# A change to a kernel

A Trainium2 kernel in Tile. Each change is traced through the code before it is run; then its result is given, and at the end why.

## The inputs

From the reference program:

~~~python
D_MODEL = 2048
BATCH = 1
SEQ = 256
DEPTH = 1
DEC_BATCH = 8
DEC_SEQ = 4
PAST_LEN = 1024
PAGE_SIZE = 128
MIX_DIM = D_MODEL
CONV_DIM = MIX_DIM // 2
ATTN_DIM = MIX_DIM - CONV_DIM
HEAD_DIM = 128
N_HEADS = ATTN_DIM // HEAD_DIM
CONV_W = 3
D_FF = 256 * ((8 * D_MODEL // 3 + 255) // 256)
PLE_DIM = 256
Q_BLOCK = 128
N_IN = 3 * CONV_DIM + 3 * ATTN_DIM + N_HEADS
EPS = 1e-6
SCALE = HEAD_DIM ** -0.5
kernel_name = "hymba_fox_shortconv_macaron_step"
_drawn_inputs = setup_inputs
def setup_inputs(seed: int = 0) -> dict:
    key = jax.random.key(seed)
    ks = jax.random.split(key, 32)
    n_pages = PAST_LEN // PAGE_SIZE
    n_used = DEC_BATCH * n_pages
    n_pool = n_used + max(1, n_used // 4)
    nrm = jax.random.normal
    f32 = jnp.float32
    page_table = jax.random.permutation(ks[0], n_pool)[:n_used].reshape(DEC_BATCH, n_pages).astype(jnp.int32)
    def gain(k, n):
        return 1.0 + 0.05 * nrm(k, (DEPTH, n), f32)
    return {
        "x_prompt": nrm(ks[1], (BATCH, SEQ, D_MODEL), f32),
        "x_sample": nrm(ks[2], (DEC_BATCH, DEC_SEQ, D_MODEL), f32),
        "p_prompt": nrm(ks[3], (DEPTH, BATCH, SEQ, PLE_DIM), f32),
        "p_sample": nrm(ks[4], (DEPTH, DEC_BATCH, DEC_SEQ, PLE_DIM), f32),
        "cache_k": nrm(ks[5], (DEPTH, n_pool, PAGE_SIZE, N_HEADS, HEAD_DIM), f32),
        "cache_v": nrm(ks[6], (DEPTH, n_pool, PAGE_SIZE, N_HEADS, HEAD_DIM), f32),
        "cache_logf": jax.nn.log_sigmoid(2.0 + nrm(ks[7], (DEPTH, n_pool, PAGE_SIZE, N_HEADS), f32)),
        "state_conv": nrm(ks[8], (DEPTH, DEC_BATCH, CONV_W - 1, CONV_DIM), f32),
        "page_table": page_table,
        "norm_ffn1": gain(ks[9], D_MODEL),
        "w_ffn1_gate": nrm(ks[10], (DEPTH, D_MODEL, D_FF), f32) * D_MODEL ** -0.5,
        "w_ffn1_up": nrm(ks[11], (DEPTH, D_MODEL, D_FF), f32) * D_MODEL ** -0.5,
        "w_ffn1_down": nrm(ks[12], (DEPTH, D_FF, D_MODEL), f32) * D_FF ** -0.5,
        "norm_mix": gain(ks[13], D_MODEL),
        "w_in": nrm(ks[14], (DEPTH, D_MODEL, N_IN), f32) * D_MODEL ** -0.5,
        "b_f": 2.0 + 0.5 * nrm(ks[15], (DEPTH, N_HEADS), f32),
        "conv_w": nrm(ks[16], (DEPTH, CONV_W, CONV_DIM), f32) * CONV_W ** -0.5,
        "norm_conv_out": gain(ks[17], CONV_DIM),
        "norm_attn_out": gain(ks[18], ATTN_DIM),
        "w_out": nrm(ks[19], (DEPTH, MIX_DIM, D_MODEL), f32) * MIX_DIM ** -0.5,
        "norm_ffn2": gain(ks[20], D_MODEL),
        "w_ffn2_gate": nrm(ks[21], (DEPTH, D_MODEL, D_FF), f32) * D_MODEL ** -0.5,
        "w_ffn2_up": nrm(ks[22], (DEPTH, D_MODEL, D_FF), f32) * D_MODEL ** -0.5,
        "w_ffn2_down": nrm(ks[23], (DEPTH, D_FF, D_MODEL), f32) * D_FF ** -0.5,
        "norm_ple": gain(ks[24], D_MODEL),
        "w_ple_gate": nrm(ks[25], (DEPTH, D_MODEL, D_MODEL), f32) * D_MODEL ** -0.5,
        "w_ple_proj": nrm(ks[26], (DEPTH, PLE_DIM, D_MODEL), f32) * PLE_DIM ** -0.5,
        "norm_final": 1.0 + 0.05 * nrm(ks[27], (D_MODEL,), f32),
    }
def setup_inputs(seed=0):
    import zlib
    import numpy as np
    out = dict(_drawn_inputs(seed))
    spreads = {}
    factors = {'norm_ffn2': 4.126, 'norm_ple': 8.0}
    for name, (base, spread) in spreads.items():
        noise = np.random.default_rng([zlib.crc32(name.encode()), seed]).standard_normal(out[name].shape)
        drawn = base * np.exp(spread * noise) if base else spread * noise
        out[name] = __import__('jax').numpy.asarray(drawn.astype(out[name].dtype))
    for name, factor in factors.items():
        out[name] = (out[name] * factor).astype(out[name].dtype)
    return out
~~~

## The kernel

This version passes the check below. Parts that the changes do not touch are left out, as marked.

~~~python
from contextlib import ExitStack
import numpy as np
import concourse.bass as bass
import concourse.tile as tile
from concourse import mybir
F32 = mybir.dt.float32
F32R = mybir.dt.float32r
I32 = mybir.dt.int32
AF = mybir.ActivationFunctionType
ALU = mybir.AluOpType
AX = mybir.AxisListType
PSUM = bass.MemoryType.PSUM
DRAM = bass.MemoryType.DRAM
P = 128
D = 2048
KT = D // P
SEQ = 256
DB = 8
DT = 4
NS = DB * DT
NT = SEQ + NS
DFF = 5632
NH = 8
CB = 8
PAGES = 8
# ... lines 26 to 32 left out
CONST_COLS = {}
def constants():
    rows = np.arange(P)
    b, h, t = rows // 32, rows % 32 // 4, rows % 4
    parts = []
    def put(name, a):
# ... lines 39 to 41 left out
        at = sum(x.shape[1] for x in parts)
        CONST_COLS[name] = (a.shape[0], at, at + a.shape[1])
        parts.append(full)
    put("ident", np.eye(P))
    put("mean", np.full((P, P), 1.0 / D))
    put("meancol", np.full((P, 1), 1.0 / D))
    put("iota", rows[:, None])
    put("headmask", h[:, None] == np.arange(NH)[None])
    put("tri", np.where(np.arange(P)[None] <= rows[:, None], 0.0, NEG))
# ... lines 51 to 61 left out
def build(nc, tc, ctx, A, O):
    def pool(name, bufs=1, to=ctx, **k):
        return to.enter_context(tc.tile_pool(name=name, bufs=bufs, reuse_waits="tile", **k))
    v, s, g, pe, sy = nc.vector, nc.scalar, nc.gpsimd, nc.tensor, nc.sync
    cst = pool("cst")
    xp = pool("xp")
    rawp = pool("rawp", RAW)
    wsp = pool("wsp", HALVES)
    drp = pool("drp", space=DRAM)
    ps = pool("ps", 1, space=PSUM)
    def bank(tag, bufs):
# ... lines 73 to 100 stand in the diff
    bf = cst.tile([NH, 1], F32, name="bf")
    wf = cst.tile([P, KT, NH], F32, name="wf")
    pidx = cst.tile([64, 1], I32, name="pidx")
    ptb = cst.tile([P, 64], I32, name="ptb")
    idx = cst.tile([P, 64], I32, name="idx")
    def small_loads():
        g.dma_start(bf, A["b_f"].rearrange("(h o) -> h o", o=1))
        g.dma_start(wf, A["w_in"][:, 6144:6152].rearrange("(k p) c -> p k c", p=P))
        g.dma_start(pidx, A["page_table"].rearrange("b (g o) -> (b g) o", o=1))
        g.dma_start(ptb, A["page_table"].rearrange("b g -> (b g)").partition_broadcast(P))
        v.tensor_scalar(idx, ptb, float(P), const("iota"), ALU.mult, ALU.add)
    rs = cst.tile([P, NT], F32, name="rs")
    acc = cst.tile([P, NT], F32, name="acc")
    acc2 = cst.tile([P, NT], F32, name="acc2")
    nt0 = cst.tile([P, NT], F32, name="nt0")
    nt1 = cst.tile([P, NT], F32, name="nt1")
    def rsqrt(out, var, t0, t1, times=1.0):
        v.tensor_scalar(t0, var, times, EPS, ALU.mult, ALU.add)
        s.activation(t1, t0, AF.Sqrt)
# ... lines 120 to 124 left out
    def norm_scale(out, squares, width):
        m = ktbank()
        pe.matmul(m[:, :NT], const("mean"), squares, start=True, stop=True)
        rsqrt(out, m[:, :NT], nt0, nt1, float(D // width))
    def split(hi, lo, x, gcol):
        s.activation(hi, x, AF.Copy, scale=gcol)
        v.scalar_tensor_tensor(lo, x, gcol, hi.bitcast(F32), ALU.mult, ALU.subtract)
    X = {}
# ... lines 133 to 141 stand in the diff
        else:
            sq = work.tile([P, NT], F32, name="sq", tag="sq", bufs=2)
            s.activation(sq, h[:, k, :], AF.Square)
# ... lines 145 to 151 stand in the diff
            if it["kind"] == "w":
                t = rawp.tile([P, it["nk"], 256], F32, name="wraw", tag="raw")
                sy.dma_start(t, it["src"].rearrange("(k p) c -> p k c", p=P))
            else:
                t = rawp.tile([P, NH * P], F32, name="page", tag="raw")
                g.indirect_dma_start(out=t, out_offset=None, in_=it["src"],
                                     in_offset=bass.IndirectOffsetOnAxis(ap=idx[:, it["j"]:it["j"] + 1], axis=0))
            it["tile"] = t
            state["loaded"] += 1
    halves = []
    def split_upto(n):
        while state["split"] < min(n, len(halves)):
            it, j = halves[state["split"]]
# ... lines 165 to 167 left out
            hi = wsp.tile([P, 2, 256], F32R, name="whi", tag="whi")
            lo = wsp.tile([P, 2, 256], F32R, name="wlo", tag="wlo")
            s.activation(hi, x, AF.Copy)
            v.tensor_tensor(lo, x, hi.bitcast(F32), ALU.subtract)
            it["parts"][j] = (hi, lo)
            state["split"] += 1
    def weight(src, k0, nk, c0):
        return dict(kind="w", src=src[k0 * P:(k0 + nk) * P, c0:c0 + 256], nk=nk, parts={})
    def page(src, j):
        return dict(kind="p", src=src, j=j)
    def pair(src, c0, kts, act, evac, k_of=lambda k: k):
        st = {}
        out = []
        chunks = [kts[i:i + 4] for i in range(0, len(kts), 4)]
        for ci, ks in enumerate(chunks):
            it = weight(src, ks[0], len(ks), c0)
            def fn(ci=ci, ks=ks, it=it):
                if ci == 0:
# ... lines 186 to 192 stand in the diff
                        w = slice(b * P, b * P + P)
                        xh, xl = act(k_of(k))
                        f = ci == 0 and j == 0
                        l = last and j == len(ks) - 1
                        pe.matmul(o, hi[:, j % 2, w], xh, start=f, stop=False)
                        pe.matmul(o, hi[:, j % 2, w], xl, start=False, stop=False)
                        pe.matmul(o, lo[:, j % 2, w], xh, start=False, stop=l)
                    if last:
                        evac(b, o)
                state["halves_used"] += len(ks) // 2
            out.append(([it], fn))
        return out
    def run_steps():
        for its, _ in steps:
            items.extend(its)
            for it in its:
                if it["kind"] == "w":
                    halves.extend((it, j) for j in range(0, it["nk"], 2))
        for its, fn in steps:
            load_upto(state["used"] + RAW)
            fn()
# ... lines 214 to 219 stand in the diff
        npairs = DFF // 256
        groups = [range(0, 2)] + [range(p, p + 4) for p in range(2, npairs, 4)]
        H = {}
        for gi, grp in enumerate(groups):
            def start():
                H["hi"] = work().tile([P, 8, NT], F32R, name="hh", tag="hh", bufs=2)
                H["lo"] = work().tile([P, 8, NT], F32R, name="hl", tag="hl", bufs=2)
            do(start)
            for pi, pr in enumerate(grp):
                sg = {}
                def gate(b, o, sg=sg):
                    w = work()
                    t = w.tile([P, NT], F32, name="tg", tag="tg", bufs=2)
                    v.tensor_tensor(t, o, rs, ALU.mult)
                    u = w.tile([P, NT], F32, name="sg", tag="sg", bufs=2)
                    s.activation(u, t, AF.Silu)
                    r = w.tile([P, NT], F32, name="sr", tag="sr", bufs=3)
                    g.tensor_tensor(r, u, rs, ALU.mult)
                    sg[b] = r
                def up(b, o, sg=sg, pi=pi):
                    t = work().tile([P, NT], F32, name="hd", tag="hd", bufs=2)
                    v.tensor_tensor(t, o, sg[b], ALU.mult)
                    k = 2 * pi + b
                    s.activation(H["hi"][:, k, :], t, AF.Copy)
                    v.tensor_tensor(H["lo"][:, k, :], t, H["hi"][:, k, :].bitcast(F32), ALU.subtract)
                steps.extend(pair(wg, pr * 256, list(range(KT)), xact, gate))
                steps.extend(pair(wu, pr * 256, list(range(KT)), xact, up))
# ... lines 247 to 249 left out
            for ob in range(KT // 2):
                def down(b, o, ob=ob, lastg=lastg):
                    k = 2 * ob + b
                    v.scalar_tensor_tensor(h[:, k, :], o, 0.5, h[:, k, :], ALU.mult, ALU.add)
                    if lastg:
                        if k == 0:
                            new_x()
# ... lines 257 to 278 stand in the diff
            t = ktbank()
            pe.transpose(t[:, 0:P], xa[:, 0, w], ident)
# ... lines 281 to 300 stand in the diff
        s.activation(wfh, wf, AF.Copy)
        v.tensor_tensor(wfl, wf, wfh.bitcast(F32), ALU.subtract)
        wh = fp.tile([P, KT, P], F32R, name="wh")
# ... lines 304 to 309 stand in the diff
            pe.matmul(fps[:, :NT], wh[:, k, :], xh, start=k == 0, stop=False)
            pe.matmul(fps[:, :NT], wh[:, k, :], xl, start=False, stop=False)
            pe.matmul(fps[:, :NT], wl[:, k, :], xh, start=False, stop=k == KT - 1)
        def t8(name):
            return fp.tile([NH, NT], F32, name=name)
        z, a, e, u, L, m = (t8(n) for n in ("fz", "fa", "fe", "fu", "fL", "fm"))
        v.tensor_tensor(z, fps[:NH, :NT], rs[:NH, :], ALU.mult)
        v.tensor_scalar(z, z, bf, None, ALU.add)
        v.scalar_tensor_tensor(a, z, -1.0, z, ALU.mult, ALU.max)
        s.activation(e, a, AF.Exp, scale=-1.0)
# ... lines 320 to 329 left out
        FT = fp.tile([NH, SEQ], F32, name="FT")
        ones = fp.tile([64, SEQ], F32, name="ones64")
        v.memset(ones, 1.0)
        v.tensor_tensor_scan(FT, ones[:NH, :], lf[:, :SEQ], 0.0, ALU.mult, ALU.add)
        sy.dma_start(FP, FT)
        np_ = ktbank()
        nat = cst.tile([P, 40], F32, name="nat")
# ... lines 337 to 375 left out
        for gi in range(2):
# ... lines 377 to 384 left out
    def qk_evac(dst, base, scale, name):
        def fn(i):
            def evac(b, o):
                hh = 2 * i + b
                t = ttile(base + hh, F32, name)
                if scale is None:
                    v.tensor_tensor(t, o, rs, ALU.mult)
                else:
                    v.scalar_tensor_tensor(t, o, scale, rs, ALU.mult, ALU.mult)
                dst[hh] = t
            return evac
        return fn
    def natural(dst_prompt, dst_sample, src):
        t = ktbank()
        pe.transpose(t[:, 0:P], src[:, 0:P], ident)
        pe.transpose(t[:, P:2 * P], src[:, P:2 * P], ident)
        pe.transpose(t[:NS, 2 * P:3 * P], src[:, SEQ:], ident)
        v.tensor_copy(dst_prompt, t[:, :2 * P].rearrange("p (j c) -> p j c", c=P))
        v.tensor_copy(dst_sample, t[:NS, 2 * P:3 * P])
    def k_out(i):
        kp = W["kp"][0]
        kn = kp.tile([P, 2, 256], F32, name="kn", tag="kn", bufs=2)
        ks = kp.tile([NS, 256], F32, name="kns", tag="kns", bufs=2)
        for b in range(2):
            natural(kn[:, :, b * P:b * P + P], ks[:, b * P:b * P + P], k_[2 * i + b])
        c = slice(i * 256, i * 256 + 256)
        g.dma_start(O["k_prompt"][:, c].rearrange("(j p) c -> p j c", p=P), kn)
        g.dma_start(O["k_sample"][:, c], ks)
    def v_evac(i):
        def evac(b, o):
# ... lines 415 to 426 stand in the diff
        for b in range(4):
            t = W["tq"][0].tile([P, NH, 32], F32, name=f"qp{gi}{b}", tag=f"t{24 + 4 * gi + b}")
            g.memset(t, 0.0)
            M["qp"][gi, b] = t
        for hh in range(NH):
            for b in range(4):
                v.tensor_copy(M["qp"][gi, b][:, hh, 4 * hh:4 * hh + 4],
                              q[hh][:, SEQ + 16 * gi + 4 * b:SEQ + 16 * gi + 4 * b + 4])
    def fb_load(gi):
        t = W["mix"][0].tile([P, 9 * P], F32, name=f"Fb{gi}", tag="fb", bufs=1)
        g.dma_start(t[:, :PAGES * P], bass.AP(tensor=FS.tensor, offset=FS.offset + gi * 4 * NH * PAGES * P,
                                              ap=[[PAGES * P, 32], [0, 4], [1, PAGES * P]]))
        M["Fb"] = t
        M["s", gi] = W["mix"][0].tile([P, PAGES * P + NS], F32, name=f"s{gi}", tag="s", bufs=2)
    def k_round(gi, r):
# ... lines 442 to 448 stand in the diff
                kT = W["kp"][0].tile([P, 512], F32, name="kT", tag="kT", bufs=3)
                if hh % 2:
# ... lines 451 to 459 stand in the diff
    def new_scores(gi):
        sc = bank("sc", 1)
        for hh in range(NH):
            for b in range(4):
                pe.matmul(sc[32 * b:32 * b + 32, :NS], M["qp"][gi, b][:, hh, :], k_[hh][:, SEQ:],
                          start=hh == 0, stop=hh == NH - 1, tile_position=(0, 32 * b))
        v.scalar_tensor_tensor(M["s", gi][:, PAGES * P:], sc[:, :NS], M["Fq"][gi], M["newbias"][gi], ALU.add, ALU.add)
    def softmax(gi):
        mx = W["mix"][0]
        x = M["s", gi]
        nm = mx.tile([P, 1], F32, name=f"nm{gi}")
        sm = mx.tile([P, 1], F32, name=f"sm{gi}")
        v.tensor_reduce(nm, x, AX.X, ALU.max, negate=True)
        s.activation(x, x, AF.Exp, bias=nm, accum_out=sm)
        ri = mx.tile([P, 1], F32, name=f"ri{gi}")
        v.reciprocal(ri, sm)
        M["hm", gi] = mx.tile([P, NH], F32, name=f"hm{gi}")
        v.tensor_scalar(M["hm", gi], const("headmask"), ri, None, ALU.mult)
    def probs_t(gi):
        pt = W["mix"][0].tile([P, 9 * P], F32, name=f"PT{gi}", tag="fb", bufs=1)
        x = M["s", gi]
        for j in range(2):
            t = ktbank()
            for i in range(4):
                c = (4 * j + i) * P
                pe.transpose(t[:, i * P:i * P + P], x[:, c:c + P], ident)
            v.tensor_copy(pt[:, j * 512:j * 512 + 512], t)
        t = ktbank()
        pe.transpose(t[:NS, :P], x[:, PAGES * P:], ident)
        v.tensor_copy(pt[:NS, 8 * P:], t[:NS, :P])
        M["PT", gi] = pt
    def v_round(gi, r):
        its = [page(A["cache_v"], (4 * gi + b) * PAGES + r) for b in range(4)]
        def fn():
            if r == 0:
                probs_t(gi)
                M["va", gi] = [bank("va", 2), bank("va", 2)]
            for e in range(2):
                for b in range(4):
                    pe.matmul(M["va", gi][e][32 * b:32 * b + 32, :], M["PT", gi][:, r * P + 32 * b:r * P + 32 * b + 32],
                              its[b]["tile"][:, e * 512:e * 512 + 512], start=r == 0, stop=False, tile_position=(0, 32 * b))
            if r == PAGES - 1:
                sample_out(gi)
        return (its, fn)
    def sample_out(gi):
        mx = W["mix"][0]
        for e in range(2):
            for b in range(4):
                pe.matmul(M["va", gi][e][32 * b:32 * b + 32, :], M["PT", gi][:NS, 8 * P + 32 * b:8 * P + 32 * b + 32],
                          M["vs"][:, e * 512:e * 512 + 512], start=False, stop=True, tile_position=(0, 32 * b))
        o = mx.tile([P, P], F32, name="so", tag="so", bufs=2)
        for hh in range(NH):
            src = M["va", gi][hh // 4][:, hh % 4 * P:hh % 4 * P + P]
            m = M["hm", gi][:, hh:hh + 1]
            if hh == 0:
# ... lines 515 to 520 stand in the diff
                      t[:, :P].rearrange("p (b h t) -> p h b t", h=NH, t=DT))
        if gi == 1:
            for hh in range(NH):
                split(za[hh][0][:, SEQ:], za[hh][1][:, SEQ:], M["oS"][:, hh, :], gain("norm_attn_out", hh))
            sq = mx.tile([P, NH, NS], F32, name="sqS")
            s.activation(sq, M["oS"], AF.Square)
            v.tensor_reduce(acc[:, SEQ:], sq.rearrange("p h n -> p n h"), AX.X, ALU.add)
    def prompt_head(hh):
        w = W["vp"][0]
        bk = w.tile([P, SEQ], F32, name="bk", tag="bk", bufs=2)
        g.dma_start(bk, FP[hh, :].partition_broadcast(P))
        m = w.tile([P, 2, P], F32, name="pm", tag="pm", bufs=2)
        g.tensor_tensor(m[:, 0, :], const("tri"), bk[:, 0:P], ALU.subtract)
        g.tensor_tensor(m[:, 1, :], const("tri"), bk[:, P:], ALU.subtract)
        sp = ktbank()
# ... lines 536 to 541 stand in the diff
        v.scalar_tensor_tensor(x[:, 2 * P:], sp[:, 2 * P:3 * P], f1, m[:, 1, :], ALU.add, ALU.add)
        st = w.tile([P, 6], F32, name="pst", tag="pst", bufs=2)
        for j, c in enumerate((slice(0, P), slice(P, 3 * P))):
            v.tensor_reduce(st[:, j:j + 1], x[:, c], AX.X, ALU.max, negate=True)
            s.activation(x[:, c], x[:, c], AF.Exp, bias=st[:, j:j + 1], accum_out=st[:, 2 + j:3 + j])
# ... lines 547 to 557 stand in the diff
        pe.matmul(o[:, P:SEQ], M["vn"][:, 1, c], pT[:, SEQ:], start=False, stop=True)
        za[hh] = (ttile(hh, F32R, f"zah{hh}"), ttile(8 + hh, F32R, f"zal{hh}"))
        split(za[hh][0][:, :SEQ], za[hh][1][:, :SEQ], o[:, :SEQ], gain("norm_attn_out", hh))
        if hh == 0:
            s.activation(acc[:, :SEQ], o[:, :SEQ], AF.Square)
        else:
            sq = w.tile([P, NT], F32, name="sq", tag="sq", bufs=2)
            s.activation(sq[:, :SEQ], o[:, :SEQ], AF.Square)
            g.tensor_tensor(acc[:, :SEQ], acc[:, :SEQ], sq[:, :SEQ], ALU.add)
    def state_in():
        t = W["fp"][0].tile([16, CB * P], F32, name="stn")
        g.dma_start(t, A["state_conv"])
        b = ktbank()
        for i in range(CB):
            pe.transpose(b[:, 16 * i:16 * i + 16], t[:, i * P:i * P + P], ident[:16, :16])
        M["st"] = cst.tile([P, CB, DB, 2], F32, name="st")
        v.tensor_copy(M["st"].rearrange("p i b t -> p (i b t)"), b[:, :CB * 16])
    def conv_pair(i):
        u = {}
        def cevac(b, o):
            t = W["vp"][0].tile([P, NT], F32, name="tC", tag="tC", bufs=3)
            v.tensor_tensor(t, o, rs, ALU.mult)
            g.tensor_tensor(t, t, rs, ALU.mult)
            u["c", b] = t
        def hevac(b, o):
            w = W["vp"][0]
            i8 = 2 * i + b
            ue = w.tile([P, UE], F32, name="ue", tag="ue", bufs=3)
            us = ue[:, 2 + SEQ:].rearrange("p (b t) -> p b t", t=6)
            g.memset(ue[:, 0:2], 0.0)
            g.tensor_copy(us[:, :, 0:2], M["st"][:, i8])
            v.tensor_tensor(ue[:, 2:2 + SEQ], o[:, :SEQ], u["c", b][:, :SEQ], ALU.mult)
            v.tensor_tensor(us[:, :, 2:6], o[:, SEQ:].rearrange("p (b t) -> p b t", t=DT),
                            u["c", b][:, SEQ:].rearrange("p (b t) -> p b t", t=DT), ALU.mult)
            y = w.tile([P, UE - 2], F32, name="cy", tag="cy", bufs=3)
            s.activation(y, ue[:, 0:UE - 2], AF.Copy, scale=gain("conv_w", i8))
            v.scalar_tensor_tensor(y, ue[:, 1:UE - 1], gain("conv_w", 8 + i8), y, ALU.mult, ALU.add)
            v.scalar_tensor_tensor(y, ue[:, 2:UE], gain("conv_w", 16 + i8), y, ALU.mult, ALU.add)
            u["y", b] = y
# ... lines 597 to 602 stand in the diff
                u["n"] = w.tile([18, 256], F32, name="cn", tag="cn", bufs=1)
            v.tensor_copy(u["n"][:, b * P:b * P + P], t[:18, :P])
            if b == 1:
                c = slice(i * 256, i * 256 + 256)
                g.dma_start(O["conv_prompt"][:, c], u["n"][0:2, :])
                g.dma_start(O["conv_sample"][:, c], u["n"][2:18, :])
        def bevac(b, o):
            w = W["vp"][0]
            i8 = 2 * i + b
            t = w.tile([P, NT], F32, name="tB", tag="tB", bufs=3)
            v.tensor_tensor(t, o, rs, ALU.mult)
# ... lines 614 to 619 left out
            split(zc[i8][0], zc[i8][1], t, gain("norm_conv_out", i8))
            if i8 == 0:
                s.activation(acc2, t, AF.Square)
            else:
                sq = w.tile([P, NT], F32, name="sq", tag="sq", bufs=2)
                s.activation(sq, t, AF.Square)
                g.tensor_tensor(acc2, acc2, sq, ALU.add)
        ks = list(range(KT))
        return (pair(A["w_in"], 1024 + i * 256, ks, xact, cevac) + pair(A["w_in"], 2048 + i * 256, ks, xact, hevac)
                + pair(A["w_in"], i * 256, ks, xact, bevac))
# ... lines 630 to 637 stand in the diff
        mx = W["mix"][0]
        M["vn"] = mx.tile([P, 2, NH * P], F32, name="vn")
        M["vs"] = mx.tile([NS, NH * P], F32, name="vs")
        M["oS"] = mx.tile([P, NH, NS], F32, name="oS")
        opened("kp")
        qpad(0)
        qpad(1)
        fb_load(0)
    def between(fill, marks):
        for i, f in enumerate(fill + [None]):
            for m in marks.get(i, []):
                steps.append(m if isinstance(m, tuple) else ([], m))
            if f is not None:
                steps.append(f)
    ks = list(range(KT))
    win = A["w_in"]
    do(mix_start)
    qe = qk_evac(q, 0, SCALE, "q")
# ... lines 656 to 666 stand in the diff
    for i in range(4):
# ... lines 668 to 674 stand in the diff
        marks.setdefault(32 + 3 * r + 1, []).append(v_round(r // PAGES, r % PAGES))
    for hh in range(NH):
# ... lines 677 to 682 stand in the diff
            k = 2 * ob + b
            t = W["vp"][0].tile([P, NT], F32, name="tB", tag="tB", bufs=3)
            v.tensor_tensor(t, o, rs, ALU.mult)
            g.tensor_tensor(h[:, k, :], h[:, k, :], t, ALU.add)
        return evac
    def out_attn(ob):
        def evac(b, o):
            k = 2 * ob + b
            w = W["vp"][0]
            t = w.tile([P, NT], F32, name="tB", tag="tB", bufs=3)
            v.tensor_tensor(t, o, rsa, ALU.mult)
            v.tensor_tensor(h[:, k, :], h[:, k, :], t, ALU.add)
            if k == 0:
                new_x()
            make_x(k, "norm_ffn2", w)
        return evac
    for ob in range(KT // 2):
        steps.extend(pair(A["w_out"], ob * 256, list(range(8)), lambda k: zc[k], out_conv(ob)))
        if ob == 0:
            do(lambda: norm_scale(rsa, acc, CB * P))
# ... lines 703 to 709 stand in the diff
    do(mix_end)
    ffn(A["w_ffn2_gate"], A["w_ffn2_up"], A["w_ffn2_down"], "norm_ple", lambda: W["f2"][0])
    E = {}
    def ple_start():
        closed("f2")
        opened("pl")
        w = W["pl"][0]
        pa = w.tile([P, 2, PLE], F32, name="pa")
        pb = w.tile([NS, PLE], F32, name="pb")
        g.dma_start(pa, A["p_prompt"].rearrange("(j p) c -> p j c", p=P))
        g.dma_start(pb, A["p_sample"])
        E["hi"] = w.tile([P, 2, NT], F32R, name="ph")
        E["lo"] = w.tile([P, 2, NT], F32R, name="plo")
        for k in range(2):
            t = ktbank()
            c = slice(k * P, k * P + P)
            pe.transpose(t[:, 0:P], pa[:, 0, c], ident)
            pe.transpose(t[:, P:2 * P], pa[:, 1, c], ident)
# ... lines 728 to 733 stand in the diff
        sg = {}
        def gate(b, o):
            w = W["pl"][0]
            t = w.tile([P, NT], F32, name="tg", tag="tg", bufs=2)
            v.tensor_tensor(t, o, rs, ALU.mult)
            u = w.tile([P, NT], F32, name="sg", tag="sg", bufs=3)
            s.activation(u, t, AF.Sigmoid)
            sg[b] = u
        def proj(b, o):
            k = 2 * i + b
# ... lines 744 to 754 stand in the diff
    for i in range(KT // 2):
# ... lines 756 to 761 stand in the diff
        pe.matmul(m[:NS, 2:3], acc[:, SEQ:], const("meancol"), start=True, stop=True)
        r, r0, r1 = (w.tile([P, 3], F32, name=n) for n in ("rf", "rf0", "rf1"))
        rsqrt(r[:, 0:2], m[:, 0:2], r0[:, 0:2], r1[:, 0:2])
        rsqrt(r[:NS, 2:3], m[:NS, 2:3], r0[:NS, 2:3], r1[:NS, 2:3])
        yp = O["y_prompt"].rearrange("(j p) c -> p j c", p=P)
        for c in (slice(0, D // 2), slice(D // 2, D)):
            v.tensor_scalar(E["yn"][:, 0, c], E["yn"][:, 0, c], r[:, 0:1], None, ALU.mult)
            s.activation(E["yn"][:, 1, c], E["yn"][:, 1, c], AF.Copy, scale=r[:, 1:2])
            sy.dma_start(yp[:, :, c], E["yn"][:, :, c])
        g.tensor_scalar(E["ys"], E["ys"], r[:NS, 2:3], None, ALU.mult)
        sy.dma_start(O["y_sample"], E["ys"])
        closed("pl")
    do(finish)
    run_steps()
_INS = {
    "x_prompt": (SEQ, D), "x_sample": (NS, D), "p_prompt": (SEQ, PLE), "p_sample": (NS, PLE),
    "cache_k": (-1, NH * P), "cache_v": (-1, NH * P), "cache_logf": (-1, P * NH), "state_conv": (DB * 2, CB * P),
    "page_table": (DB, PAGES), "norm_ffn1": (D,), "w_ffn1_gate": (D, DFF), "w_ffn1_up": (D, DFF),
    "w_ffn1_down": (DFF, D), "norm_mix": (D,), "w_in": (D, 6152), "b_f": (NH,), "conv_w": (3 * CB * P,),
    "norm_conv_out": (CB * P,), "norm_attn_out": (NH * P,), "w_out": (D, D), "norm_ffn2": (D,),
    "w_ffn2_gate": (D, DFF), "w_ffn2_up": (D, DFF), "w_ffn2_down": (DFF, D), "norm_ple": (D,),
    "w_ple_gate": (D, D), "w_ple_proj": (PLE, D), "norm_final": (D,),
}
_OUTS = [
    ("y_prompt", (SEQ, D), (1, SEQ, D)), ("y_sample", (NS, D), (DB, DT, D)),
    ("k_prompt", (SEQ, NH * P), (1, 1, SEQ, NH, P)), ("v_prompt", (SEQ, NH * P), (1, 1, SEQ, NH, P)),
    ("logf_prompt", (SEQ, NH), (1, 1, SEQ, NH)), ("conv_prompt", (2, CB * P), (1, 1, 2, CB * P)),
    ("k_sample", (NS, NH * P), (1, DB, DT, NH, P)), ("v_sample", (NS, NH * P), (1, DB, DT, NH, P)),
    ("logf_sample", (NS, NH), (1, DB, DT, NH)), ("conv_sample", (DB * 2, CB * P), (1, DB, 2, CB * P)),
]
def kernel(**inputs):
# ... lines 793 to 797 left out
    arrays, A, O = {}, {}, {}
    host = {n: np.ascontiguousarray(np.asarray(inputs[n]).reshape(shape)) for n, shape in _INS.items()}
    host["consts"] = constants()
    for name, a in host.items():
        arrays[f"in_{name}_dram"] = a
        A[name] = nc.dram_tensor(f"in_{name}_dram", a.shape, _mybir.dt.from_np(a.dtype), kind="ExternalInput").ap()
    for i, (name, shape, _) in enumerate(_OUTS):
        O[name] = nc.dram_tensor(f"out_{i}_dram", shape, F32, kind="ExternalOutput").ap()
# ... lines 806 to 809 left out
~~~

## The check

Each version is built for the chip and then run in the instruction-level simulator with its race detector on. The run must end, and the outputs must be finite and agree with the reference within bounds. A version can fail by a data race, a semaphore race, a deadlock, NaN or inf, wrong values, a read of memory that it has not written, or a refusal by the build. The simulator fills memory that was never written with NaN and refuses most reads of bytes that still belong to an earlier tile. Tile gives a tile its slot at its first write; tiles of one tag take their slots in the order in which the code first writes them, while other ready work may be reordered; a deadlock over slots is found when the kernel is built. The race detector takes semaphore waits and drains, with what follows from them, as order. Queue order serves between TensorE's matmuls and transposes, except in the row-tile case below; on another engine it does not order a compute instruction's write after an earlier compute instruction's read, whatever the distance. It also counts as data races, when nothing orders them, two engines on one PSUM bank and 32-partition quadrant, reads included; two matmuls from different row tiles of one tiling mode into one bank and quadrant; and two Pool instructions in which different Q7 cores both read or both write the same 16 partitions, the cores being counted from each operand's start partition. A wait on an engine's compute instruction covers its earlier compute instructions. Most reads of SBUF or PSUM bytes last written under another tensor's name are refused, padding included.

## Change 1, to the kernel above

~~~diff
--- before.py
+++ after.py
@@ -73,28 +73,36 @@
         return ps.tile([P, 512], F32, name=tag, tag=tag, bufs=bufs)
     def mmbank():
         return bank("mm", 3)
+    spare = {"tags": [("kt", 2), ("va", 2)], "at": 0}
     def ktbank():
-        return bank("kt", 2)
+        names = [n for n, c in spare["tags"] for _ in range(c)]
+        spare["at"] += 1
+        n = names[spare["at"] % len(names)]
+        return bank(n, dict(spare["tags"])[n])
     cols = A["consts"].shape[1]
     C = cst.tile([P, cols], F32, name="consts")
     h = cst.tile([P, KT, NT], F32, name="h")
-    s.dma_start(C, A["consts"])
     def const(name):
         r, a, b = CONST_COLS[name]
         return C[:r, a:b]
     ident = const("ident")
-    gn = cst.tile([120, P], F32, name="gn")
     gT = cst.tile([P, 120], F32, name="gT")
-    at = 0
     G = {}
-    for name in ("norm_ffn1", "norm_mix", "norm_ffn2", "norm_ple", "norm_final", "norm_conv_out", "norm_attn_out", "conv_w"):
-        n = A[name].shape[0] // P
-        s.dma_start(gn[at:at + n, :], A[name].rearrange("(k p) -> k p", p=P))
-        G[name] = at
-        at += n
-    gps = ktbank()
-    pe.transpose(gps[:, :120], gn, ident[:120, :120])
-    v.tensor_copy(gT, gps[:, :120])
+    def load_gains(names, at):
+        rows = sum(A[n].shape[0] for n in names) // P
+        t = cst.tile([rows, P], F32, name=f"gn{at}")
+        r = 0
+        for name in names:
+            n = A[name].shape[0] // P
+            s.dma_start(t[r:r + n, :], A[name].rearrange("(k p) -> k p", p=P))
+            G[name] = at + r
+            r += n
+        return t, at
+    def turn_gains(t, at):
+        b = ktbank()
+        r = t.shape[0]
+        pe.transpose(b[:, :r], t, ident[:r, :r])
+        v.tensor_copy(gT[:, at:at + r], b[:, :r])
     def gain(name, k):
         a = G[name] + k
         return gT[:, a:a + 1]
@@ -133,9 +141,9 @@
     def new_x():
         X["hi"] = xp.tile([P, KT, NT], F32R, name="xh", tag="xh")
         X["lo"] = xp.tile([P, KT, NT], F32R, name="xl", tag="xl")
-    def make_x(k, gname, work, sq_eng=None):
+    def make_x(k, gname, work):
         split(X["hi"][:, k, :], X["lo"][:, k, :], h[:, k, :], gain(gname, k))
-        squares(k, work, sq_eng)
+        squares(k, work)
     def squares(k, work, sq_eng=None):
         if k == 0:
             s.activation(acc, h[:, k, :], AF.Square)
@@ -145,7 +153,7 @@
             (sq_eng or g).tensor_tensor(acc, acc, sq, ALU.add)
     steps = []
     items = []
-    state = dict(loaded=0, split=0, used=0, halves_used=0)
+    state = dict(loaded=0, split=0, used=0, halves_used=0, chunk=0)
     def load_upto(n):
         while state["loaded"] < min(n, len(items)):
             it = items[state["loaded"]]
@@ -186,7 +194,10 @@
                     st["ps"] = [mmbank(), mmbank()]
                 last = ci == len(chunks) - 1
                 split_upto(state["halves_used"] + HALVES)
+                state["chunk"] += 1
                 for b in range(2):
+                    if b == 1:
+                        run_deferred()
                     o = st["ps"][b][:, :NT]
                     for j, k in enumerate(ks):
                         hi, lo = it["parts"][j // 2 * 2]
@@ -214,6 +225,15 @@
             state["used"] += len(its)
     def do(fn):
         steps.append(([], fn))
+    deferred = []
+    def defer(fn, chunks=1):
+        deferred.append((state["chunk"] + chunks, fn))
+    def run_deferred(force=False):
+        due = [d for d in deferred if force or d[0] <= state["chunk"]]
+        for d in due:
+            deferred.remove(d)
+        for _, fn in due:
+            fn()
     def xact(k):
         return X["hi"][:, k, :], X["lo"][:, k, :]
     def ffn(wg, wu, wd, nextgain, work):
@@ -257,22 +277,22 @@
                         make_x(k, nextgain, work())
                 steps.extend(pair(wd, ob * 256, list(range(k0, k0 + nb)),
                                   lambda k: (H["hi"][:, k, :], H["lo"][:, k, :]), down, k_of=lambda k, k0=k0: k - k0))
-        do(lambda: norm_scale(rs, acc, D))
+        do(lambda: defer(lambda: norm_scale(rs, acc, D)))
     W = {}
-    def opened(name):
+    def opened(name, side="left"):
         st = ExitStack()
-        W[name] = (pool(name, to=st), st)
+        W[name] = (pool(name, to=st, side=side), st)
     def closed(name):
         W.pop(name)[1].close()
-    st0 = ExitStack()
-    xs = pool("xs", to=st0)
-    new_x()
-    for c in range(4):
+    def x_load(c):
+        xs = W["xs"][0]
         cs = slice(c * 512, c * 512 + 512)
-        xa = xs.tile([P, 2, 512], F32, name="xa", tag="xa", bufs=3)
-        xb = xs.tile([NS, 512], F32, name="xb", tag="xb", bufs=3)
-        s.dma_start(xa, A["x_prompt"][:, cs].rearrange("(j p) c -> p j c", p=P))
+        xa = xs.tile([P, 2, 512], F32, name="xa", tag="xa", bufs=4)
+        xb = xs.tile([NS, 512], F32, name="xb", tag="xb", bufs=4)
+        sy.dma_start(xa, A["x_prompt"][:, cs].rearrange("(j p) c -> p j c", p=P))
         s.dma_start(xb, A["x_sample"][:, cs])
+        return xa, xb
+    def x_turn(c, xa, xb):
         for i in range(4):
             k = 4 * c + i
             w = slice(i * P, i * P + P)
@@ -281,20 +301,54 @@
             pe.transpose(t[:, P:2 * P], xa[:, 1, w], ident)
             pe.transpose(t[:, 2 * P:NT], xb[:, w], ident[:NS, :NS])
             v.tensor_copy(h[:, k, :], t[:, :NT])
-            make_x(k, "norm_ffn1", xs)
-    norm_scale(rs, acc, D)
-    st0.close()
+            split(X["hi"][:, k, :], X["lo"][:, k, :], h[:, k, :], gain("norm_ffn1", k))
+    def x_squares(c):
+        for k in range(4 * c, 4 * c + 4):
+            squares(k, W["xs"][0])
+    new_x()
+    opened("xs", "right")
     do(lambda: opened("f1"))
     ffn(A["w_ffn1_gate"], A["w_ffn1_up"], A["w_ffn1_down"], "norm_mix", lambda: W["f1"][0])
-    steps.insert(40, ([], small_loads))
     do(lambda: closed("f1"))
+    def first(i, c):
+        run = steps[i][1]
+        def fn():
+            x_turn(c, *xin[c])
+            if c < 3:
+                run()
+                x_squares(c)
+            else:
+                x_squares(c)
+                norm_scale(rs, acc, D)
+                run()
+                closed("xs")
+        steps[i] = (steps[i][0], fn)
+    for c in range(4):
+        first(2 + c, c)
+    def later_loads():
+        t = load_gains(["norm_mix", "norm_ffn2", "norm_ple", "norm_final", "norm_conv_out", "norm_attn_out", "conv_w"], 16)
+        turn_gains(*t)
+        small_loads()
+    steps.insert(60, ([], later_loads))
+    a, b = CONST_COLS["ident"][1:]
+    s.dma_start(C[:, a:b], A["consts"][:, a:b])
+    g1 = load_gains(["norm_ffn1"], 0)
+    for its, _ in steps[2:6]:
+        items.extend(its)
+    xin = []
+    for c in range(4):
+        xin.append(x_load(c))
+        load_upto(c + 1)
+    items.clear()
+    s.dma_start(C[:, b:], A["consts"][:, b:])
+    turn_gains(*g1)
     M = {}
     q, k_, za, zc = [None] * NH, [None] * NH, [None] * NH, [None] * CB
     def ttile(i, dt, name):
         return W["tq"][0].tile([P, NT], dt, name=name, tag=f"t{i}")
     FS = drp.tile([DB, NH, PAGES, P], F32, name="FS")
     FP = drp.tile([NH, SEQ], F32, name="FP")
-    def fgate():
+    def fsplit():
         fp = W["fp"][0]
         wfh = fp.tile([P, KT, NH], F32R, name="wfh")
         wfl = fp.tile([P, KT, NH], F32R, name="wfl")
@@ -304,6 +358,10 @@
         wl = fp.tile([P, KT, P], F32R, name="wl")
         v.tensor_copy(wh.rearrange("p k (r c) -> p k r c", c=NH), wfh.bitcast(F32).unsqueeze(2).to_broadcast([P, KT, 16, NH]))
         v.tensor_copy(wl.rearrange("p k (r c) -> p k r c", c=NH), wfl.bitcast(F32).unsqueeze(2).to_broadcast([P, KT, 16, NH]))
+        M["wf"] = wh, wl
+    def fgate():
+        fp = W["fp"][0]
+        wh, wl = M["wf"]
         fps = mmbank()
         for k in range(KT):
             xh, xl = xact(k)
@@ -415,12 +473,14 @@
             hh = 2 * i + b
             t = W["kp"][0].tile([P, NT], F32, name="vt", tag="vt", bufs=2)
             v.tensor_tensor(t, o, rs, ALU.mult)
-            c = slice(hh * P, hh * P + P)
-            natural(M["vn"][:, :, c], M["vs"][:, c], t)
-            if b == 1:
-                c = slice(i * 256, i * 256 + 256)
-                g.dma_start(O["v_prompt"][:, c].rearrange("(j p) c -> p j c", p=P), M["vn"][:, :, c])
-                g.dma_start(O["v_sample"][:, c], M["vs"][:, c])
+            def out():
+                c = slice(hh * P, hh * P + P)
+                natural(M["vn"][:, :, c], M["vs"][:, c], t)
+                if b == 1:
+                    c = slice(i * 256, i * 256 + 256)
+                    g.dma_start(O["v_prompt"][:, c].rearrange("(j p) c -> p j c", p=P), M["vn"][:, :, c])
+                    g.dma_start(O["v_sample"][:, c], M["vs"][:, c])
+            defer(out)
         return evac
     def qpad(gi):
         M.setdefault("qp", {})
@@ -442,7 +502,8 @@
         its = [page(A["cache_k"], (4 * gi + b) * PAGES + r) for b in range(4)]
         def fn():
             sc = bank("sc", 1)
-            for hh in range(NH):
+            kTs = {}
+            def turn(hh):
                 t = ktbank()
                 for b in range(4):
                     pe.transpose(t[:, b * P:b * P + P], its[b]["tile"][:, hh * P:hh * P + P], ident)
@@ -451,9 +512,17 @@
                     v.tensor_copy(kT, t)
                 else:
                     s.activation(kT, t, AF.Copy)
+                kTs[hh] = kT
+            def score(hh):
                 for b in range(4):
-                    pe.matmul(sc[32 * b:32 * b + 32, :P], M["qp"][gi, b][:, hh, :], kT[:, b * P:b * P + P],
+                    pe.matmul(sc[32 * b:32 * b + 32, :P], M["qp"][gi, b][:, hh, :], kTs[hh][:, b * P:b * P + P],
                               start=hh == 0, stop=hh == NH - 1, tile_position=(0, 32 * b))
+            for hh in range(NH):
+                turn(hh)
+                if hh >= 2:
+                    score(hh - 2)
+            score(NH - 2)
+            score(NH - 1)
             c = slice(r * P, r * P + P)
             v.scalar_tensor_tensor(M["s", gi][:, c], sc[:, :P], M["Fq"][gi], M["Fb"][:, c], ALU.add, ALU.subtract)
         return (its, fn)
@@ -515,6 +584,9 @@
                 v.tensor_scalar(o, src, m, None, ALU.mult)
             else:
                 v.scalar_tensor_tensor(o, src, m, o, ALU.mult, ALU.add)
+        defer(lambda: sample_turn(gi, o))
+    def sample_turn(gi, o):
+        mx = W["mix"][0]
         t = ktbank()
         pe.transpose(t[:, :P], o, ident)
         v.tensor_copy(M["oS"][:, :, 16 * gi:16 * gi + 16].rearrange("p h (b t) -> p h b t", t=DT),
@@ -536,6 +608,10 @@
         pe.matmul(sp[:, 0:P], q[hh][:, 0:P], k_[hh][:, 0:P], start=True, stop=True)
         pe.matmul(sp[:, P:3 * P], q[hh][:, P:SEQ], k_[hh][:, 0:SEQ], start=True, stop=True)
         x = w.tile([P, 3 * P], F32, name="px", tag="px", bufs=2)
+        defer(lambda: prompt_soft(hh, bk, m, sp, x), 0)
+        defer(lambda: prompt_turn(hh, x), 2)
+    def prompt_soft(hh, bk, m, sp, x):
+        w = W["vp"][0]
         f0, f1 = M["nat"][:, 16 + hh:17 + hh], M["nat"][:, 24 + hh:25 + hh]
         v.scalar_tensor_tensor(x[:, 0:P], sp[:, 0:P], f0, m[:, 0, :], ALU.add, ALU.add)
         v.scalar_tensor_tensor(x[:, P:2 * P], sp[:, P:2 * P], f1, bk[:, 0:P], ALU.add, ALU.subtract)
@@ -547,11 +623,16 @@
         v.reciprocal(st[:, 4:6], st[:, 2:4])
         for j, c in enumerate((slice(0, P), slice(P, 3 * P))):
             v.tensor_scalar(x[:, c], x[:, c], st[:, 4 + j:5 + j], None, ALU.mult)
+    def prompt_turn(hh, x):
+        w = W["vp"][0]
         t = ktbank()
         for j in range(3):
             pe.transpose(t[:, j * P:j * P + P], x[:, j * P:j * P + P], ident)
         pT = w.tile([P, 3 * P], F32, name="pT", tag="pT", bufs=2)
         s.activation(pT, t[:, :3 * P], AF.Copy)
+        defer(lambda: prompt_values(hh, pT))
+    def prompt_values(hh, pT):
+        w = W["vp"][0]
         o = ktbank()
         c = slice(hh * P, hh * P + P)
         pe.matmul(o[:, :SEQ], M["vn"][:, 0, c], pT[:, :SEQ], start=True, stop=False)
@@ -597,6 +678,9 @@
             uc = w.tile([P, 18], F32, name="uc", tag="uc", bufs=2)
             v.tensor_copy(uc[:, 0:2], ue[:, SEQ:SEQ + 2])
             v.tensor_copy(uc[:, 2:18].rearrange("p (b t) -> p b t", t=2), us[:, :, 4:6])
+            defer(lambda: conv_out(b, uc))
+        def conv_out(b, uc):
+            w = W["vp"][0]
             t = ktbank()
             pe.transpose(t[:18, :P], uc, ident)
             if b == 0:
@@ -630,8 +714,7 @@
     def mix_start():
         opened("tq")
         opened("fp")
-        fgate()
-        state_in()
+        fsplit()
     def kv_start():
         closed("fp")
         opened("mix")
@@ -656,11 +739,15 @@
     ke = qk_evac(k_, 8, None, "k")
     for i in range(4):
         steps.extend(pair(win, 3072 + i * 256, ks, xact, qe(i)))
+        if i == 0:
+            do(fgate)
+            do(state_in)
+    do(lambda: run_deferred(True))
     do(kv_start)
     fill, marks = [], {}
     for i in range(4):
         fill += pair(win, 4096 + i * 256, ks, xact, ke(i))
-        marks[4 * i + 4] = [lambda i=i: k_out(i)]
+        marks[4 * i + 4] = [lambda i=i: defer(lambda: k_out(i))]
     for r in range(PAGES):
         marks.setdefault(2 * r + 1, []).append(k_round(0, r))
     marks[16] += [lambda: new_scores(0), lambda: softmax(0), lambda: fb_load(1), lambda: new_scores(1)]
@@ -668,7 +755,8 @@
         fill += pair(win, 5120 + i * 256, ks, xact, v_evac(i))
     for r in range(PAGES):
         marks.setdefault(16 + 2 * r + 1, []).append(k_round(1, r))
-    marks.setdefault(32, []).extend([lambda: softmax(1), lambda: closed("kp"), lambda: opened("vp")])
+    marks.setdefault(32, []).extend([lambda: run_deferred(True), lambda: softmax(1), lambda: closed("kp"), lambda: opened("vp"),
+                                      lambda: spare.update(tags=[("kt", 2), ("sc", 1)])])
     for i in range(CB // 2):
         fill += conv_pair(i)
     for r in range(2 * PAGES):
@@ -677,6 +765,8 @@
         marks.setdefault(32 + 5 * hh + 2, []).append(lambda hh=hh: prompt_head(hh))
     between(fill, marks)
     rsa = cst.tile([P, NT], F32, name="rsa")
+    do(lambda: run_deferred(True))
+    do(lambda: spare.update(tags=[("kt", 2), ("va", 2)]))
     do(lambda: norm_scale(rs, acc2, CB * P))
     def out_conv(ob):
         def evac(b, o):
@@ -703,7 +793,7 @@
     for ob in range(KT // 2):
         steps.extend(pair(A["w_out"], ob * 256, list(range(8, 16)), lambda k: za[k - 8], out_attn(ob)))
     def mix_end():
-        norm_scale(rs, acc, D)
+        defer(lambda: norm_scale(rs, acc, D))
         for n in ("vp", "mix", "tq"):
             closed(n)
         opened("f2")
@@ -728,6 +818,8 @@
             pe.transpose(t[:, 2 * P:NT], pb[:, c], ident[:NS, :NS])
             s.activation(E["hi"][:, k, :], t[:, :NT], AF.Copy)
             v.tensor_tensor(E["lo"][:, k, :], t[:, :NT], E["hi"][:, k, :].bitcast(F32), ALU.subtract)
+        E["one"] = w.tile([P, 1], F32, name="one")
+        v.memset(E["one"], 1.0)
         E["yn"] = w.tile([P, 2, D], F32, name="yn")
         E["ys"] = w.tile([NS, D], F32, name="ys")
     def ple_pair(i):
@@ -744,11 +836,13 @@
             w = W["pl"][0]
             v.tensor_tensor(sg[b], o, sg[b], ALU.mult)
             v.tensor_tensor(h[:, k, :], h[:, k, :], sg[b], ALU.add)
+            y = w.tile([P, NT], F32, name="yt", tag="yt", bufs=3)
+            s.activation(y, h[:, k, :], AF.Copy, scale=gain("norm_final", k))
             squares(k, w, v)
-            y = w.tile([P, NT], F32, name="yt", tag="yt", bufs=2)
-            s.activation(y, h[:, k, :], AF.Copy, scale=gain("norm_final", k))
             c = slice(k * P, k * P + P)
-            natural(E["yn"][:, :, c], E["ys"][:, c], y)
+            if k == KT - 1:
+                s.activation(E["one"], E["one"], AF.Sqrt)
+            defer(lambda: natural(E["yn"][:, :, c], E["ys"][:, c], y))
         return (pair(A["w_ple_gate"], i * 256, ks, xact, gate)
                 + pair(A["w_ple_proj"], i * 256, [0, 1], lambda k: (E["hi"][:, k, :], E["lo"][:, k, :]), proj))
     do(ple_start)
@@ -756,6 +850,7 @@
         steps.extend(ple_pair(i))
     def finish():
         w = W["pl"][0]
+        run_deferred(True)
         m = ktbank()
         for j in range(2):
             pe.matmul(m[:, j:j + 1], acc[:, j * P:j * P + P], const("meancol"), start=True, stop=True)
~~~

### Trace

1. Hunks in order.
 - `ktbank` rotates over `spare["tags"]`: kt x2 and va x2. Gain loading is split into `load_gains` and `turn_gains`, and the consts DMA is cut in two.
 - `make_x` loses `sq_eng`, and `state` gains `chunk`.
 - `pair` counts chunks and calls `run_deferred` at b == 1. `defer` and `run_deferred` are new.
 - The norm after `ffn` is deferred.
 - Pool `xs` goes to side "right" with four buffers. `x_load` is new, `x_turn` and `x_squares` are folded into steps 2 to 5, four weights are preloaded, and `later_loads` is inserted at step 60.
 - `fgate` is split into `fsplit` and `fgate`.
 - Deferred: `v_evac` output, `sample_turn`, prompt soft, turn and values, `conv_out`, `k_out`, `natural`.
 - `k_round` scores two heads late.
 - `spare` switches to kt x2 and sc x1 at mark 32, and back after the fill.
 - `E["one"]` is new, and `yt` goes from 2 to 3 buffers.

2. PSUM total. mm 3, kt 2, sc 1 and va 2 make 8 banks, the Trainium skill's per-partition count in its PSUM page. The rotation adds no tag, and each tag keeps its bufs. Closed.

3. Can a spare bank collide with a long-lived one? `M["va", gi]` is held over eight rounds. Fill has 16 K chunks, 16 V chunks and 4*12 = 48 conv chunks, 80 in all. `v_round` marks are 33, 36, ..., 78. The switch to `[("kt", 2), ("sc", 1)]` is the last entry of mark 32, so no `ktbank` takes va afterwards. `k_round` takes sc at marks 1 to 15 and 17 to 31, and `new_scores` at 16, all before the switch. The return to va comes after the fill, when `sample_out(1)` at mark 78 has already read va directly; only `sample_turn` is deferred. Closed.

4. Deferred order around the prompt heads. Head hh stands at mark 34+5hh. With chunk count N there, soft is due at N, so it runs in chunk N+1 at b == 1. Turn is due at N+2 and runs there; values are added with +1 and run in N+3. The next head comes at N+5.
 - hh = 0: fill[34], fill[35], fill[36].
 - hh = 4: mark 54.
 - hh = 7: mark 69, values in fill[71].

 `bk`, `pm`, `px` and `pT` with two buffers never have three live. Does another `ktbank` chain close on `sp`? At mark 54 `sample_turn(0)` is queued before soft and takes one bank of three. Soft on the vector engine needs no later bank, so there is no cycle.

5. `sample_turn(1)` splits into `za[hh]` for all eight heads. It is queued at mark 78 and runs in fill[78]; `za[7]` was made in fill[71]. It writes `acc[:, SEQ:]`, while the heads write `acc[:, :SEQ]`. The forced run after the fill precedes the norms. `run_deferred(True)` makes only one pass, so a function that defers again would be left over; only `prompt_turn` does, and it is long done. Closed.

6. Deferred work against closing pools.
 - V pair 3 ends at fill[31] and its `out` is queued for the next chunk. Mark 32 starts with `run_deferred(True)`, before `closed("kp")`. `vt` has two buffers for b = 0 and 1, both read in the next chunk.
 - `k_out(3)`, queued at mark 16, runs in fill[16] with kp open.
 - `conv_out`: the H pairs end at fill 39, 51, 63 and 75 and run one chunk later, with vp open. `uc` has two buffers for two users.
 - Can evac(0)'s deferral run in its own chunk at b == 1, before evac(1)? It is recorded as chunk+1 and the test is `d[0] <= state["chunk"]`, so no.
 - Last PLE pair: `finish` forces the run before using `E["yn"]`.

 Closures capture call-local `b`, `uc`, `o`, `y` and `c`, and `i=i` in the `k_out` marks. Closed.

7. Deferred norm. After ffn1 it runs in chunk 1 of q pair 0; the first read of `rs` is that pair's evac in chunk 4, and `fgate` comes after the pair. After `mix_end` it runs in chunk 1 of the first gate pair, before the chunk-4 read. After ffn2 it runs in PLE chunk 1, and `squares(0)` overwrites `acc` only in chunk 5. Its tiles `nt0`, `nt1`, `acc` and `rs` are in cst. Conv and V evacs read `rs` undeferred, before `norm_scale(rs, acc2)`. Closed.

8. Start-up. steps[0] opens f1, steps[1] is `start`, and steps[2..5] are the four chunks of the first gate pair (lists of four k). Step 2+c turns k = 4c..4c+3, exactly what chunk c multiplies. Step 5 does `x_squares(3)` and `norm_scale` before `run()`, whose evac reads `rs`. Squares start with k = 0 in step 2, which initialises `acc`. `new_x()` precedes all writes. `xin` is filled before `run_steps`.

9. Item bookkeeping. Four items are preloaded and `loaded` = 4. `items.clear()` follows, and `run_steps` extends again with the same dicts in the same order, so indices 0 to 3 already have `tile`. `first` keeps `steps[i][0]`. RAW is set in a left-out line, but a `k_round` reads four page tiles together for every head, so at least four slots exist. No preload waits on a later release.

10. Constants and gains. `ident` is put first, so a, b = 0, 128, and the DMAs cover 0:128 and 128:end; `b:` leaves no gap. `norm_ffn1` fills gT 0:16. The later list is 16*4+8+8+24 = 104 rows, reaching 120. The transpose takes [104, P] with ident[:104, :104]. First use of a later gain is `norm_mix` in ffn1's last group. ffn1 has about 25+5*49 = 270 steps, so step 60 is well before. `wf`, `bf` and `idx` are loaded there too, and `const("iota")` is loaded. Closed.

11. Space beside f1. xs holds xa 4*2048, xb 4*2048 and sq 2*1152, that is 18688 bytes. f1 holds hh and hl 4*9216 plus eleven 1152-byte tiles, 49536 bytes. Together 68 KB, below the mix phase, where tq (about 36 KB), mix (about 27 KB) and vp (about 28 KB) are open over the same fixed pools. xs opens before f1 and closes first; the "right" side makes that independent of the left stack. Whether the builder takes `side` is not printed.

12. `k_round` pipeline. turn(0), turn(1), turn(2), score(0), turn(3), score(1), ..., turn(7), score(5), score(6), score(7). At turn(3) the slot of kT0 is needed, and score(0) stands before it; three buffers suffice. Scores still run in order hh = 0 to 7, so `start=hh == 0` opens each quadrant first. Transposes between them go to another bank. The score matmuls use row position 0 with columns 32b, so no two row tiles meet in one bank.

13. `fgate` after q pair 0 takes a third mm bank while that pair's two are being released. `M["wf"]` and `stn` live in fp, closed only in `kv_start`. In `fgate` up to four spare banks rotate where two did, and va is idle.

14. PLE. `E["one"]` is memset before its in-place Sqrt. `yt` is written before `squares`, which only reads h. With two deferred per pair, three buffers hold. The final `ktbank` m follows the forced run. Operands are legal: ScalarE and VectorE on SBUF or PSUM, and Pool touches no PSUM in new code.

15. Weighing. No fault was found. The riskiest new access is the reuse of sc and va as scratch banks beside the long va accumulation. The `spare.update` at the end of mark 32, before `v_round` at 33, closes it. What remains is the unseen `side` argument and the left-out lines. The forecast is a pass.

Verdict before the run: it passes the check (chance of passing: 88 in 100).

### Result

The version passed the check.

## Why change 1 passed

A near version read memory that it had not written, or went out of bounds:

~~~text
RuntimeError: Attempt to read data for sbuf tensor rs_80 (id: 14) accessed memory that's uninitialized
~~~

From that version to this one:

~~~diff
--- before.py
+++ after.py
@@ -315,8 +315,11 @@
         def fn():
             x_turn(c, *xin[c])
-            run()
-            x_squares(c)
-            if c == 3:
+            if c < 3:
+                run()
+                x_squares(c)
+            else:
+                x_squares(c)
                 norm_scale(rs, acc, D)
+                run()
                 closed("xs")
         steps[i] = (steps[i][0], fn)
~~~

The tightest place is the first gate pair, where the input norm is interleaved with the matmuls. Steps 2 to 5 hold its four chunks, and chunk c multiplies k = 4c to 4c+3, which `x_turn(c, *xin[c])` has just filled. Only the last chunk evacuates: `if last:` calls `evac(b, o)`, and `gate` then executes `v.tensor_tensor(t, o, rs, ALU.mult)`. So `rs` must be written before `run()` for c = 3, but not earlier. The branch `else:` does that: `x_squares(c)` completes `acc` with k = 12 to 15, `norm_scale(rs, acc, D)` writes `rs`, and only then comes `run()`.

The near version called `run()` first for every c and `norm_scale` afterwards. Its fourth trip traced the read of `rs` ahead of the first write. Tile orders a read only behind writes already traced, so no wait could supply the value. The message names `rs_80` as uninitialized, which fits this `gate` read. It names no instruction, but the reordered lines are the only difference between the versions. For c < 3 `run()` evacuates nothing, so the old order remains harmless there. The deciding rule comes from the code order and the message: for most reads, a tile's first write must be traced before its first read.

On a chip. No chip run of this version is shown, and a pass in the simulator leaves that open.

The trace in hindsight. The forecast was right. Step 8 decided it: it places `norm_scale` before `run()`, "whose evac reads `rs`". Step 11 is false: "xa 4*2048" should be 4*4096, since `xa` is [P, 2, 512] in F32. With xb 4*2048 and sq 2*1152, xs holds 26880 bytes, not "18688 bytes", and with f1's 49536 the sum is 76416, not "68 KB". That still lies below the tq, mix and vp total of roughly 93000 bytes, so its conclusion stands. Step 9 inferred the left-out RAW from `k_round`, and step 11 left the `side` argument open. The pass settles that the builder accepts `side` and that slots and space suffice. The closing step ranked the spare PSUM banks as the riskiest access, although the near version failed at the `rs` order.

To carry over. When a change interleaves a norm with the chunks of the first matmul pair, find the chunk whose evacuation reads the scale tile and check that the call writing that tile is issued before it.
